# A change to a kernel

A Trainium2 kernel in Tile. Each change is traced through the code before it is run; then its result is given, and at the end why.

## The inputs

From the reference program:

~~~python
D_MODEL = 2048
BATCH = 1
SEQ = 256
DEPTH = 2
N_MIXERS = 2
N_SSD_LAYERS = (DEPTH + 1) // 2
N_DSA_LAYERS = DEPTH // 2
DN_ALPHA = (2.0 * DEPTH) ** 0.25
DN_BETA = (8.0 * DEPTH) ** -0.25
LN_EPS = 1e-5
RMS_EPS = 1e-6
SSD_EXPAND = 2
SSD_D_INNER = SSD_EXPAND * D_MODEL
SSD_HEAD_DIM = 64
SSD_N_HEADS = SSD_D_INNER // SSD_HEAD_DIM
SSD_N_GROUPS = 8
SSD_HEADS_PER_GROUP = SSD_N_HEADS // SSD_N_GROUPS
SSD_D_STATE = 128
SSD_D_CONV = 4
SSD_CHUNK = 256
SSD_CONV_DIM = SSD_D_INNER + 2 * SSD_N_GROUPS * SSD_D_STATE
SSD_IN_DIM = SSD_D_INNER + SSD_CONV_DIM + SSD_N_HEADS
SSD_NORM_GROUP = SSD_D_INNER // SSD_N_GROUPS
DSA_N_HEADS = 32
DSA_HEAD_DIM = 128
DSA_WIDTH = DSA_N_HEADS * DSA_HEAD_DIM
DSA_Q_RANK = 512
DSA_KV_RANK = 256
IDX_N_HEADS = 16
IDX_HEAD_DIM = 64
IDX_TOPK = 256
Q_BLOCK = 128
DSA_IN_DIM = DSA_Q_RANK + DSA_KV_RANK + IDX_HEAD_DIM + IDX_N_HEADS + DSA_WIDTH
kernel_name = 'hybrid_ssd_dsa_deepnorm'
~~~

The reference program's inputs, by name, type and shape:

~~~text
x: float32 [1, 256, 2048]
ssd_w_in: float32 [1, 2048, 10304]
ssd_conv_w: float32 [1, 4, 6144]
ssd_conv_b: float32 [1, 6144]
ssd_dt_bias: float32 [1, 64]
ssd_a_log: float32 [1, 64]
ssd_d_skip: float32 [1, 64]
ssd_norm_g: float32 [1, 4096]
ssd_w_out: float32 [1, 4096, 2048]
dsa_w_in: float32 [1, 2048, 4944]
dsa_q_norm_g: float32 [1, 512]
dsa_kv_norm_g: float32 [1, 256]
dsa_w_uq: float32 [1, 512, 4096]
dsa_w_uk: float32 [1, 32, 256, 128]
dsa_w_uv: float32 [1, 32, 256, 128]
dsa_w_idx_q: float32 [1, 512, 1024]
dsa_w_out: float32 [1, 4096, 2048]
ln_g: float32 [2, 2048]
ln_b: float32 [2, 2048]
~~~

## The kernel

This version passes the check below.

~~~python
import math
from contextlib import ExitStack
import concourse.bass as bass
import concourse.tile as tile
from concourse import mybir
from concourse.masks import make_identity
from concourse._compat import with_exitstack
F32 = mybir.dt.float32
F32R = mybir.dt.float32r
I32 = mybir.dt.int32
AF = mybir.ActivationFunctionType
ALU = mybir.AluOpType
PSUM = bass.MemoryType.PSUM
P = 128
T = 256
D = 2048
KT = D // P
NG = 8
NH1 = 64
NH2 = 32
NIX = 16
ALPHA = 4.0 ** 0.25
LN_EPS = 1e-5
RMS_EPS = 1e-6
ATT_SCALE = 128.0 ** -0.5
BIG = 1.5e38
GONE = -3.4e38
MAGIC = 1597463007.0
A2 = -(0.5 ** (1 / 3))
A1 = (-A2 / 2) ** (1 / 3)
A0 = -((A1 / 2) ** (1 / 3))
MAGIC1 = MAGIC + math.log2(-A0) * 2.0 ** 23 - 2.0 ** 31
PC_CONV = 0
PC_NORM = 240
PC_SKIP = 272
PC_LNG = 304
PC_LNB = 320
PC_QG = 336
PC_KVG = 340
PC_N = 342
RAW = 4
SPLIT = 4
DT_AT = 2
ON_ACT = 1
EARLY = 8
HELD = 6
LAST = 8
AHEAD = 4
class Unit:
    def __init__(self, src, width, pe):
        self.src, self.width, self.pe = src, width, pe
class Stream:
    def __init__(self, nc, wraw, whi, wlo):
        self.nc, self.wraw, self.whi, self.wlo = nc, wraw, whi, wlo
        self.units, self.starts, self.active = [], {}, []
        self.raws, self.parts, self.halfway = {}, {}, {}
        self.pos = self.ready = 0
        self.limit = 1 << 30
        self.homes = {}
    def add(self, src, width, pe):
        self.units.append(Unit(src, width, pe))
        return len(self.units) - 1
    def side(self, i, gen):
        self.starts.setdefault(i, []).append(gen)
    def load(self, i):
        if i < len(self.units):
            u = self.units[i]
            r = self.wraw.tile([P, 1024], F32, tag="raw", name=f"raw{i}")
            self.nc.sync.dma_start(r[:, :u.width], u.src)
            self.raws[i] = r
    def convert(self, i, eng, later=False):
        if i < len(self.units):
            w = self.units[i].width
            r = self.raws.pop(i)
            ph, pl = (self.homes[i],) * 2 if i in self.homes else (self.whi, self.wlo)
            h = ph.tile([P, 1024], F32R, tag="hi", name=f"hi{i}")
            l = pl.tile([P, 1024], F32R, tag="lo", name=f"lo{i}")
            self.nc.scalar.activation(h[:, :w], r[:, :w], AF.Copy)
            self.parts[i] = (h, l)
            self.halfway[i] = (l[:, :w], r[:, :w], h[:, :w].bitcast(F32))
        if not later:
            self.finish(i, eng)
    def finish(self, i, eng):
        if i in self.halfway:
            eng.tensor_sub(*self.halfway.pop(i))
        self.load(i + RAW)
    def start(self, i):
        assert i == self.ready
        self.convert(i, None, later=True)
        self.ready += 1
    def convert_to(self, end, eng=None):
        while self.ready < min(end, self.limit):
            self.convert(self.ready, eng or self.nc.vector)
            self.ready += 1
    def run(self, end):
        while self.pos < end:
            i = self.pos
            self.convert_to(i + SPLIT)
            self.units[i].pe(*self.parts.pop(i))
            self.active += [fn(*a) for fn, *a in self.starts.pop(i, [])]
            self.active = [g for g in self.active if next(g, self) is not self]
            self.pos += 1
    def drain(self):
        for g in self.active:
            for _ in g:
                pass
        self.active = []
@with_exitstack
def trunk_kernel(ctx: ExitStack, tc: tile.TileContext, x, xt, w1, wdt, dtp, prm, wo1,
                 wkv, wcq, wix, wg, wab, wo2, lnr, out):
    nc = tc.nc
    ctx.enter_context(tc.manual_schedule())
    cpool = ctx.enter_context(tc.tile_pool(name="cpool", bufs=1))
    big = ctx.enter_context(tc.tile_pool(name="big", bufs=1))
    wraw = ctx.enter_context(tc.tile_pool(name="wraw", bufs=RAW))
    whi = ctx.enter_context(tc.tile_pool(name="whi", bufs=SPLIT))
    wlo = ctx.enter_context(tc.tile_pool(name="wlo", bufs=SPLIT))
    dram = ctx.enter_context(tc.tile_pool(name="dram", bufs=1, space=bass.MemoryType.DRAM))
    p_acc = ctx.enter_context(tc.tile_pool(name="p_acc", bufs=3, space=PSUM))
    p_y = ctx.enter_context(tc.tile_pool(name="p_y", bufs=2, space=PSUM))
    p_m = ctx.enter_context(tc.tile_pool(name="p_m", bufs=2, space=PSUM))
    p_s = ctx.enter_context(tc.tile_pool(name="p_s", bufs=1, space=PSUM))
    st = Stream(nc, wraw, whi, wlo)
    v = nc.vector
    def acc_tile(name):
        return p_acc.tile([P, 512], F32, tag="acc", name=name)
    def y_tile(name):
        return p_y.tile([P, 512], F32, tag="y", name=name)
    def m_tile(name):
        return p_m.tile([P, 512], F32, tag="m", name=name)
    def s_tile(name):
        return p_s.tile([P, 512], F32, tag="s", name=name)
    xT = big.tile([P, KT, 2 * T], F32R, tag="A", name="xT")
    scr = big.tile([P, 8192], F32, tag="C", name="scr")
    xr = scr[:, 0:4096].rearrange("p (k t) -> p k t", k=KT)
    w_dt = scr[:, 4096:5120].rearrange("p (k c) -> p k c", k=KT)
    par = cpool.tile([P, PC_N], F32, tag="par", name="par")
    dtb = cpool.tile([NH1, 2], F32, tag="dtb", name="dtb")
    nc.gpsimd.dma_start(dtb, dtp)
    nc.gpsimd.dma_start(par, prm)
    ident = cpool.tile([P, P], F32, tag="ident", name="ident")
    make_identity(nc, ident)
    cmask = cpool.tile([P, 384], F32, tag="cmask", name="cmask")
    nc.gpsimd.memset(cmask, 1.0)
    for a, w in ((0, 256), (256, 128)):
        nc.gpsimd.affine_select(out=cmask[:, a:a + w], in_=cmask[:, a:a + w], pattern=[[1, w]],
                                compare_op=ALU.is_ge, fill=0.0, base=0, channel_multiplier=-1)
    sel = cpool.tile([P, 2, P], F32, tag="sel", name="sel")
    nc.gpsimd.memset(sel, 0.0)
    for k in range(2):
        nc.gpsimd.memset(sel[:, k, k:k + 1], 1.0 / 512.0)
    convh = cpool.tile([P, 240], F32, tag="convh", name="convh")
    yg = [big.tile([P, KT, 2 * T], F32R, tag="B", name="yg0"), None]
    def rsqrt(pool, dst, val, n, w, tag):
        t = pool.tile([n, w], F32, tag=tag, name=tag)
        v.tensor_scalar(dst.bitcast(I32), val.bitcast(I32), -0.5, MAGIC, op0=ALU.mult,
                        op1=ALU.add)
        for k in range(3):
            v.tensor_mul(t, dst, dst)
            v.scalar_tensor_tensor(t, t, -0.5, val, op0=ALU.mult, op1=ALU.mult)
            v.scalar_tensor_tensor(dst, t, 1.5, dst, op0=ALU.add, op1=ALU.mult)
    def rsqrt1_steps(dst, val, t):
        v.tensor_scalar(dst.bitcast(I32), val.bitcast(I32), -0.5, MAGIC1, op0=ALU.mult,
                        op1=ALU.add)
        for a in (A0, A1, A2):
            yield
            v.tensor_scalar(t, dst, dst, val, op0=ALU.mult, op1=ALU.mult)
            yield
            v.scalar_tensor_tensor(dst, t, -3.0 * a * a, dst, op0=ALU.add, op1=ALU.mult)
    def now(gen):
        for _ in gen:
            pass
    ssd = ExitStack()
    sp1 = ssd.enter_context(tc.tile_pool(name="sp1", bufs=1))
    sp2 = ssd.enter_context(tc.tile_pool(name="sp2", bufs=2))
    sp3 = ssd.enter_context(tc.tile_pool(name="sp3", bufs=3))
    acs_d = dram.tile([NH1, T], F32, tag="acs_d", name="acs_d")
    dtk = sp1.tile([P, 2, NH1], F32, tag="dtk", name="dtk")
    ask = sp1.tile([P, 2, NH1], F32, tag="ask", name="ask")
    p_dt = y_tile("p_dt")
    def small(k, n=T):
        return scr[0:NH1, 5120 + T * k:5120 + T * k + n]
    def dt_steps():
        x0, e, s, z, q, dtT, acs = (small(k) for k in range(7))
        an = small(7, 1)
        nc.scalar.activation(x0, p_dt[0:NH1, 0:T], AF.Identity, bias=dtb[:, 0:1])
        nc.scalar.activation(an, dtb[:, 1:2], AF.Exp)
        v.scalar_tensor_tensor(e, x0, -1.0, x0, op0=ALU.mult, op1=ALU.min)
        v.tensor_scalar_mul(an, an, -1.0)
        nc.scalar.activation(e, e, AF.Exp)
        v.tensor_scalar_add(s, e, 2.0)
        v.reciprocal(z, s)
        yield
        v.tensor_mul(s, e, z)
        v.tensor_mul(z, s, s)
        v.tensor_scalar_mul(q, z, 1.0 / 17.0)
        yield
        for c in (15, 13, 11, 9, 7, 5, 3):
            v.scalar_tensor_tensor(q, q, 1.0 / c, z, op0=ALU.add, op1=ALU.mult)
            if c in (11, 5):
                yield
        yield
        v.scalar_tensor_tensor(q, q, 1.0, s, op0=ALU.add, op1=ALU.mult)
        v.tensor_scalar_max(x0, x0, 0.0)
        v.scalar_tensor_tensor(dtT, q, 2.0, x0, op0=ALU.mult, op1=ALU.add)
        v.tensor_scalar_mul(x0, dtT, an)
        v.tensor_tensor_scan(acs, x0, x0, 0.0, ALU.add, ALU.bypass)
        nc.gpsimd.dma_start(acs_d, acs)
        yield
        yield
        pt = m_tile("p_dtt")
        for k, src in enumerate((dtT, acs)):
            for h in range(2):
                o = k * 128 + h * 64
                nc.tensor.transpose(pt[:, o:o + 64], src[:, h * P:(h + 1) * P],
                                    ident[0:NH1, 0:NH1])
        yield
        v.tensor_copy(dtk.rearrange("p a b -> p (a b)"), pt[:, 0:128])
        v.tensor_copy(ask.rearrange("p a b -> p (a b)"), pt[:, 128:256])
        yield
        yg[1] = big.tile([P, KT, 2 * T], F32R, tag="C", name="yg1")
        yield
    def stream_w(half, cell, name):
        def pe(h, l):
            if half == 0:
                cell["ps"] = acc_tile(name)
            ps, xs = cell["ps"], cell["x"][0]
            for k in range(8):
                kt = half * 8 + k
                nc.tensor.matmul(ps, h[:, k * P:(k + 1) * P], xs[:, kt, :], start=(kt == 0),
                                 stop=False, skip_group_check=True)
            for k in range(8):
                kt = half * 8 + k
                nc.tensor.matmul(ps[:, 0:T], l[:, k * P:(k + 1) * P], xs[:, kt, 0:T],
                                 start=False, stop=(kt == 15), skip_group_check=True)
        return pe
    def halves(dst, ps):
        nc.scalar.activation(dst, ps[:, T:2 * T], AF.Copy)
        yield
        v.tensor_add(dst, ps[:, 0:T], dst)
        yield
    G = [dict() for _ in range(NG)]
    MS = {}
    def conv_steps(g, kind, ci, cc, cell):
        ps = cell["ps"]
        acc = sp3.tile([P, T], F32, tag="cacc", name=f"ca{cc}")
        rw = sp3.tile([P, T], F32, tag="craw", name=f"cr{cc}")
        def w(k):
            return convh[:, cc * 5 + k:cc * 5 + k + 1]
        yield from halves(rw, ps)
        nc.scalar.activation(acc, rw, AF.Identity, scale=w(3), bias=w(4))
        yield
        for k in (2, 1, 0):
            d = 3 - k
            v.scalar_tensor_tensor(acc[:, d:], rw[:, :T - d], w(k), acc[:, d:],
                                   op0=ALU.mult, op1=ALU.add)
        yield
        nc.scalar.activation(rw, acc, AF.Tanh)
        yield
        if kind == "x":
            dst = sp2.tile([P, T], F32, tag="xs", name=f"xs{g}_{ci}", bufs=12)
        else:
            dst = sp1.tile([P, T], F32, tag=kind, name=f"{kind}{g}")
        v.scalar_tensor_tensor(dst, rw, 1.0, acc, op0=ALU.add, op1=ALU.mult)
        G[g][(kind, ci)] = dst
        yield
    def z_steps(g, ci, cell):
        ps = cell["ps"]
        zs = sp2.tile([P, T], F32, tag="zs", name=f"zs{g}_{ci}", bufs=4)
        yield from halves(zs, ps)
        th = sp3.tile([P, T], F32, tag="craw", name=f"zt{g}_{ci}")
        nc.scalar.activation(th, zs, AF.Tanh, scale=0.5)
        yield
        v.scalar_tensor_tensor(zs, th, 1.0, zs, op0=ALU.add, op1=ALU.mult)
        G[g][("z", ci)] = zs
        yield
    def cb_steps(g):
        pm = m_tile(f"cb{g}")
        b, c = G[g][("B", 0)], G[g][("C", 0)]
        nc.tensor.matmul(pm[:, 0:256], b[:, 0:P], c, start=True, stop=True)
        nc.tensor.matmul(pm[:, 256:384], b[:, P:T], c[:, P:T], start=True, stop=True)
        yield
        cm = sp2.tile([P, 384], F32, tag="cbm", name=f"cbm{g}")
        v.tensor_mul(cm, pm[:, 0:384], cmask)
        G[g]["cbm"] = cm
        yield
    def abc_steps(g, c):
        h = g * 8 + 2 * c
        a = sp3.tile([P, 2, T], F32, tag="abc", name=f"abc{h}")
        nc.gpsimd.dma_start(a, acs_d[h:h + 2, :].rearrange("(o h) t -> o h t", o=1)
                            .broadcast_to([P, 2, T]))
        G[g][("abc", c)] = a
        yield
    def m_steps(g, c):
        a = G[g].pop(("abc", c))
        es = []
        for k in range(2):
            hh = g * 8 + 2 * c + k
            e = sp3.tile([P, 384], F32, tag="E", name=f"E{hh}")
            for s, o in ((0, 0), (1, 256)):
                src, dst = a[:, k, s * P:T], e[:, o:o + T - s * P]
                if k < ON_ACT:
                    nc.scalar.activation(dst, src, AF.Relu, scale=-1.0, bias=ask[:, s, hh:hh + 1])
                else:
                    v.tensor_scalar(dst, src, ask[:, s, hh:hh + 1], 0.0,
                                    op0=ALU.subtract, op1=ALU.min)
            es.append(e)
        yield
        for k, e in enumerate(es):
            nc.scalar.activation(e, e, AF.Exp, scale=-1.0 if k < ON_ACT else 1.0)
        yield
        ms = []
        for k, e in enumerate(es):
            hh = g * 8 + 2 * c + k
            m = sp2.tile([P, 384], F32, tag="M", name=f"M{hh}", bufs=4)
            v.tensor_mul(m, e, G[g]["cbm"])
            ms.append(m)
        G[g][("M", c)] = ms
        yield
    def xst_steps(g, half):
        xsT = sp2.tile([P, 2, 2, P], F32, tag="xsT", name=f"xsT{g}_{half}")
        pm = m_tile(f"pxs{g}_{half}")
        for c in (0, 1):
            for s in (0, 1):
                o = (2 * s + c) * P
                nc.tensor.transpose(pm[:, o:o + P],
                                    G[g][("x", 2 * half + c)][:, s * P:(s + 1) * P], ident)
        yield
        h0 = g * 8 + 4 * half
        v.tensor_mul(xsT.rearrange("p s c (k q) -> p s (c k) q", k=2),
                     pm.rearrange("p (s h q) -> p s h q", s=2, h=4),
                     dtk[:, :, h0:h0 + 4].unsqueeze(3).broadcast_to([P, 2, 4, 64]))
        G[g][("xsT", half)] = xsT
        yield
    def y_steps(g, half):
        py = y_tile(f"y{g}_{half}")
        xsT = G[g][("xsT", half)]
        ms = [G[g].pop(("M", 2 * half + c)) for c in (0, 1)]
        for c in (0, 1):
            for s in (0, 1):
                ws = slice(s * 256, 256 + s * 128)
                for k in (0, 1):
                    ks = slice(64 * k, 64 * k + 64)
                    nc.tensor.matmul(py[ks, c * T + s * P:(c + 1) * T], xsT[:, s, c, ks],
                                     ms[c][k][:, ws], start=(c == 0 and s == 0),
                                     stop=(s == 1), skip_group_check=True)
        yield
        vts = [G[g][("x", 2 * half + c)] for c in (0, 1)]
        for c, vt in enumerate(vts):
            j = PC_SKIP + g * 4 + 2 * half + c
            v.scalar_tensor_tensor(vt, vt, par[:, j:j + 1], py[:, c * T:(c + 1) * T],
                                   op0=ALU.mult, op1=ALU.add)
            v.tensor_mul(vt, vt, G[g].pop(("z", 2 * half + c)))
        yield
        sqs = [sp2.tile([P, T], F32, tag="sq", name=f"sq{g}_{2 * half + c}", bufs=3)
               for c in (0, 1)]
        for vt, sq in zip(vts, sqs):
            nc.scalar.activation(sq, vt, AF.Square)
        yield
        if half == 0:
            nc.gpsimd.tensor_add(sqs[1], sqs[1], sqs[0])
            G[g]["sq"] = sqs[1]
            return
        for sq in sqs:
            nc.gpsimd.tensor_add(sq, sq, G[g].pop("sq"))
            G[g]["sq"] = sq
        yield
        yield
        yield
        b, k = divmod(g, 2)
        if k == 0:
            MS[b] = s_tile(f"ms{b}")
        nc.tensor.matmul(MS[b][:, 0:T], sel[:, k, :], sq, start=(k == 0), stop=(k == 1))
        yield
    def norm_steps(b):
        ms = sp1.tile([2, T], F32, tag="ms", name=f"msv{b}")
        nc.scalar.activation(ms, MS[b][0:2, 0:T], AF.Copy)
        md, rd = (dram.tile([2, T], F32, tag=t, name=f"{t}{b}") for t in ("ms_d", "rs_d"))
        nc.gpsimd.dma_start(md, ms)
        col = sp1.tile([P, 4], F32, tag="col", name=f"col{b}")
        rcl = sp1.tile([P, 4], F32, tag="rcl", name=f"rcl{b}")
        nc.gpsimd.dma_start(col, md.rearrange("g (q j) -> (g q) j", j=4))
        yield
        yield
        yield
        v.tensor_scalar_add(col, col, 4.0 * RMS_EPS)
        rsqrt(sp1, rcl, col, P, 4, "rq")
        nc.gpsimd.dma_start(rd.rearrange("g (q j) -> (g q) j", j=4), rcl)
        rb = sp1.tile([P, 2, T], F32, tag="rb", name=f"rbs{b}")
        nc.gpsimd.dma_start(rb, rd.rearrange("(o g) t -> o g t", o=1).broadcast_to([P, 2, T]))
        yield
        yield
        yield
        fts = {}
        for c in range(10):
            if c > 1:
                cc = 8 * b + c - 2
                dst = yg[cc // 16][:, cc % 16, :]
                v.tensor_sub(dst[:, T:2 * T], fts.pop(c - 2), dst[:, 0:T].bitcast(F32))
            if 0 < c < 9:
                cc = 8 * b + c - 1
                nc.scalar.activation(yg[cc // 16][:, cc % 16, 0:T], fts[c - 1], AF.Copy)
            if c < 8:
                g, cc = 2 * b + c // 4, 8 * b + c
                ft = fts[c] = sp3.tile([P, T], F32, tag="yf", name=f"yf{cc}")
                v.scalar_tensor_tensor(ft, G[g].pop(("x", c % 4)),
                                       par[:, PC_NORM + cc:PC_NORM + cc + 1],
                                       rb[:, c // 4, :], op0=ALU.mult, op1=ALU.mult)
            yield
            if b < 3:
                yield
    xcell = [xT]
    for g in range(NG):
        for kind, n in (("B", 1), ("C", 1), ("x", 4), ("z", 4)):
            for ci in range(n):
                cell = {"x": xcell}
                for half in range(2):
                    k = len(st.units)
                    i = st.add(w1[k], 1024, stream_w(half, cell, f"acc{k}"))
                if kind == "z":
                    st.side(i, (z_steps, g, ci, cell))
                else:
                    cc = {"x": g * 4 + ci, "B": 32 + g, "C": 40 + g}[kind]
                    st.side(i, (conv_steps, g, kind, ci, cc, cell))
    n_ssd = len(st.units)
    def out_proj(arr, act, name, evac, lead, tail, hold):
        cells = [{} for _ in range(4)]
        def mm(n, kb, h, l, half, part=None, cols=(0, 512), first=0):
            c0, c1 = cols
            ps = cells[n]["ps"][half][:, c0:c1] if part is None else part
            for k in range(2):
                kk = kb * 2 + k
                a = act[kk // 16][:, kk % 16, :]
                ah = a[:, half * P:(half + 1) * P]
                al = a[:, T + half * P:T + (half + 1) * P]
                hs, ls = h[:, k * 512 + c0:k * 512 + c1], l[:, k * 512 + c0:k * 512 + c1]
                nc.tensor.matmul(ps, ah, hs, start=(kk == 2 * first), stop=False)
                nc.tensor.matmul(ps, ah, ls, start=False, stop=False)
                nc.tensor.matmul(ps, al, hs, start=False, stop=(kk == 31))
        held = []
        def unit(n, kb):
            def pe(h, l):
                if kb == 0:
                    mk = (acc_tile, y_tile)[n % 2]
                    cells[n]["ps"] = [mk(f"{name}{n}_{j}") for j in range(2)]
                mm(n, kb, h, l, 0)
                if n == 3 and kb >= 16 - hold:
                    held.append((n, kb, h, l))
                    if kb == 15:
                        tail(cells[n], held, mm)
                else:
                    mm(n, kb, h, l, 1)
            i = st.add(arr[n * 16 + kb], 1024, pe)
            if kb == 15 and n < 3:
                for half in range(2):
                    st.side(i, (evac, n, half, cells[n]))
        for n in (0, 1):
            for kb in range(lead):
                unit(n, kb)
        for n in (0, 1):
            for kb in range(lead, 16):
                unit(n, kb)
        for n in (2, 3):
            for kb in range(16):
                unit(n, kb)
    L = {}
    def residual(n, half, cell):
        cs = slice(n * 512, (n + 1) * 512)
        rr = L["r"][:, half, cs]
        v.scalar_tensor_tensor(rr, L["x"][:, half, cs], ALPHA, cell["ps"][half],
                               op0=ALU.mult, op1=ALU.add)
        for k in range(2):
            v.bn_stats(L["st"][:, half, 2 * n + k, :], rr[:, k * T:(k + 1) * T])
        yield
    out_proj(wo1, yg, "o1_", residual, 12, lambda *a: L["tail1"](*a), HELD)
    n_o1 = len(st.units)
    st.limit = n_o1 + AHEAD
    st.side(DT_AT, (dt_steps,))
    for g in range(NG):
        u = 20 * g
        gap = 5 if g < 7 else 2
        st.side(u + 9, (cb_steps, g))
        st.side(u + 13, (xst_steps, g, 0))
        st.side(u + 18, (xst_steps, g, 1))
        for c in range(4):
            st.side(max(u + 5 + gap * c, 9 + c), (abc_steps, g, c))
            st.side(u + 13 + gap * c, (m_steps, g, c))
            if c % 2:
                st.side(u + 18 + max(gap * c, 2 * c), (y_steps, g, c // 2))
        if g % 2:
            st.side(u + 18 + gap * 3 + 7, (norm_steps, g // 2))
    def load_x(a, b):
        nc.sync.dma_start(xr[:, a:b, :], xt[:, a:b, :])
    def split_x(a, b):
        nc.scalar.activation(xT[:, a:b, 0:T], xr[:, a:b, :], AF.Copy)
        v.tensor_sub(xT[:, a:b, T:2 * T], xr[:, a:b, :], xT[:, a:b, 0:T].bitcast(F32))
    nc.sync.dma_start(w_dt, wdt)
    load_x(0, 2)
    load_x(2, 4)
    load_x(4, 8)
    load_x(8, 12)
    st.load(0)
    load_x(12, 16)
    for i in range(1, RAW):
        st.load(i)
    for kt in range(KT):
        nc.tensor.matmul(p_dt[0:NH1, 0:T], w_dt[:, kt, :], xr[:, kt, :],
                         start=(kt == 0), stop=(kt == KT - 1))
    split_x(0, 4)
    split_x(4, 8)
    split_x(8, 12)
    st.convert_to(1)
    split_x(12, 16)
    st.convert_to(2)
    v.tensor_scalar_mul(convh, par[:, PC_CONV:PC_CONV + 240], 0.5)
    st.run(n_ssd + 27)
    ssd.close()
    d1 = ctx.enter_context(tc.tile_pool(name="d1", bufs=1))
    between = ExitStack()
    wmore = between.enter_context(tc.tile_pool(name="wmore", bufs=6))
    for i in (-2, -1, 0, 1, 2, 3, 8, 9):
        st.homes[n_o1 + i] = wmore
    rx = big.tile([P, 4, D], F32, tag="A", name="rx")
    L["r"], L["x"] = rx[:, 0:2, :], rx[:, 2:4, :]
    x1f = [rx[:, 2 + k, 0:512].rearrange("p (j t) -> p j t", j=4) for k in range(2)]
    L["st"] = d1.tile([P, 2, 8, 6], F32, tag="st", name="st1")
    for n in range(2):
        cs = slice(n * 1024, (n + 1) * 1024)
        nc.gpsimd.dma_start(L["x"][:, :, cs], x[:, cs].rearrange("(h p) c -> p h c", p=P))
    x1_d = dram.tile([P, 2, D], F32, tag="x1_d", name="x1_d")
    def ln_stats(half):
        mv, rs, ve, t = (d1.tile([P, k], F32, tag=f"{t}{half}", name=f"{t}{half}")
                         for t, k in (("mv", 2), ("rs", 1), ("ve", 1), ("t", 1)))
        v.bn_aggr(mv, L["st"][:, half].rearrange("p a b -> p (a b)"))
        v.tensor_scalar_add(ve, mv[:, 1:2], LN_EPS)
        return mv, rs, rsqrt1_steps(rs, ve, t)
    X1 = []
    def stream_tok(kb, width, cell, name, held=None):
        def mm(kb, h, l, half):
            ps = cell["ps"][half][:, 0:width]
            for k in range(2):
                kt = kb * 2 + k
                ah = X1[0][:, kt, half * P:(half + 1) * P]
                al = X1[0][:, kt, T + half * P:T + (half + 1) * P]
                hs, ls = h[:, k * width:(k + 1) * width], l[:, k * width:(k + 1) * width]
                nc.tensor.matmul(ps, ah, hs, start=(kt == 0), stop=False)
                nc.tensor.matmul(ps, ah, ls, start=False, stop=False)
                nc.tensor.matmul(ps, al, hs, start=False, stop=(kt == 15))
        def pe(h, l):
            if kb == 0:
                cell["ps"] = [acc_tile(f"{name}{j}") for j in range(2)]
            mm(kb, h, l, 0)
            if held is None:
                mm(kb, h, l, 1)
                return
            held.append((kb, h, l))
            L["early"](kb)
            if len(held) == EARLY:
                for a in held:
                    mm(*a, 1)
                st.limit = 1 << 30
                st.convert_to(n_o1 + EARLY + 4)
        return pe
    GT = {}
    def gate_steps(h, cell):
        ps, d2 = cell["ps"], L["d2"]
        g = d2.tile([P, T], F32, tag="gate", name=f"gate{h}", bufs=12)
        yield from halves(g, ps)
        th = d2.tile([P, T], F32, tag="og", name=f"gth{h}", bufs=3)
        nc.scalar.activation(th, g, AF.Tanh, scale=0.5)
        yield
        v.scalar_tensor_tensor(g, th, 1.0, g, op0=ALU.add, op1=ALU.mult)
        GT[h] = g
        yield
    def add_gate(h):
        cell = {"x": xcell}
        for half in range(2):
            i = st.add(wg[h * 2 + half], 1024, stream_w(half, cell, f"g{h}"))
        st.side(i, (gate_steps, h, cell))
    A = {}
    def lat_norm(cell, width, g0, nt, name, dst):
        bs = d1.tile([P, 2, 6], F32, tag=name + "b", name=name + "b")
        mv = d1.tile([P, 2, 2], F32, tag=name + "m", name=name + "m")
        ss = d1.tile([P, 2], F32, tag=name + "s", name=name + "s")
        rs = d1.tile([P, 2], F32, tag=name + "r", name=name + "r")
        ps, tok = cell["ps"], A[name]
        for half in range(2):
            nc.scalar.activation(tok[:, half, :], ps[half][:, 0:tok.shape[2]], AF.Copy)
            v.bn_stats(bs[:, half], ps[half][:, 0:width])
        yield
        for half in range(2):
            v.bn_aggr(mv[:, half, :], bs[:, half])
        v.tensor_mul(ss, mv[:, :, 0], mv[:, :, 0])
        v.scalar_tensor_tensor(ss, ss, RMS_EPS, mv[:, :, 1], op0=ALU.add, op1=ALU.add)
        rsqrt(d1, rs, ss, P, 2, "sq")
        for half in range(2):
            v.tensor_scalar_mul(tok[:, half, 0:width], tok[:, half, 0:width], rs[:, half:half + 1])
        yield
        yield
        for q in range(nt // 2):
            pm = m_tile(f"{name}t{q}")
            for k in range(2):
                for half in range(2):
                    o = k * T + half * P
                    c = (2 * q + k) * P
                    nc.tensor.transpose(pm[:, o:o + P], tok[:, half, c:c + P], ident)
            yield
            for k in range(2):
                kt = 2 * q + k
                gs = par[:, g0 + kt:g0 + kt + 1]
                hi, lo = A[dst][:, kt, 0:T], A[dst][:, kt, T:2 * T]
                nc.scalar.activation(hi, pm[:, k * T:(k + 1) * T], AF.Copy, scale=gs)
                v.scalar_tensor_tensor(lo, pm[:, k * T:(k + 1) * T], gs, hi.bitcast(F32),
                                       op0=ALU.mult, op1=ALU.subtract)
            yield
    def kidx_steps(cell):
        yield
        tok, kd = A["kv"], A["kd"]
        v.tensor_scalar_mul(A["wi"], tok[:, :, 320:336], 0.25 * 0.125)
        for k in range(2):
            v.tensor_copy(kd[:, :, k * 64:(k + 1) * 64], tok[:, :, 256:320])
        yield
        yield
        pm = m_tile("kdt")
        for half in range(2):
            nc.tensor.transpose(pm[:, half * P:(half + 1) * P], kd[:, half, :], ident)
        yield
        v.tensor_copy(A["kp"], pm[:, 0:T])
        yield
    cells = {"kv": {}, "q": {}}
    held = []
    for kb in range(8):
        i = st.add(wcq[kb], 1024, stream_tok(kb, 512, cells["q"], "qp",
                                             held if kb < EARLY else None))
    st.side(i, (lat_norm, cells["q"], 512, PC_QG, 4, "q", "cqT"))
    for kb in range(8):
        i = st.add(wkv[kb], 672, stream_tok(kb, 336, cells["kv"], "kvp"))
    st.side(i, (lat_norm, cells["kv"], 256, PC_KVG, 2, "kv", "ckvT"))
    st.side(i, (kidx_steps, cells["kv"]))
    gates = iter(range(NH2))
    for _ in range(3):
        add_gate(next(gates))
    def idx_pe(q, cell):
        def pe(h, l):
            cell["ps"] = acc_tile(f"ix{q}")
            for k in range(2):
                ps = cell["ps"][:, k * T:(k + 1) * T]
                for kt in range(4):
                    o = (k * 4 + kt) * P
                    nc.tensor.matmul(ps, h[:, o:o + P], cqT[:, kt, 0:T], start=(kt == 0), stop=False)
                    nc.tensor.matmul(ps, h[:, o:o + P], cqT[:, kt, T:2 * T], start=False, stop=False)
                    nc.tensor.matmul(ps, l[:, o:o + P], cqT[:, kt, 0:T], start=False, stop=(kt == 3))
        return pe
    def idx_steps(q, cell):
        qx = A["qx"][:, q]
        nc.scalar.activation(qx.rearrange("p a b -> p (a b)"), cell["ps"], AF.Copy)
        yield
        yield
        kp = A["kp"]
        wi = A["wi"]
        sc = A["sc"]
        for k in range(2):
            c = 2 * q + k
            pj = y_tile(f"sa{c}"), m_tile(f"sb{c}")
            for a, w, b, n in ((P, T, 0, T), (0, P, T, P)):
                for j in range(2):
                    js = slice(64 * j, 64 * j + 64)
                    nc.tensor.matmul(pj[j][:, b:b + n], qx[js, k, a:w], kp[js, 0:n],
                                     start=True, stop=True, skip_group_check=True)
            yield
            for j in range(2):
                r = A["ra"][:, k, j * 384:(j + 1) * 384]
                nc.scalar.activation(r, pj[j][:, 0:384], AF.Relu)
            for j in range(2):
                r = A["ra"][:, k, j * 384:(j + 1) * 384]
                hd = 2 * c + j
                for a, b, n, h in ((128, 0, 256, 1), (0, 256, 128, 0)):
                    v.scalar_tensor_tensor(sc[:, a:a + n], r[:, b:b + n], wi[:, h, hd:hd + 1],
                                           sc[:, a:a + n], op0=ALU.mult, op1=ALU.add)
        yield
    def top_steps():
        sc = A["sc"]
        for k in range(8):
            for j, (a, b) in enumerate(((0, 128), (128, 384))):
                m8 = d2.tile([P, 8], F32, tag=f"m8{j}", name=f"m8_{k}_{j}")
                v.max(m8, sc[:, a:b])
                v.match_replace(sc[:, a:b], m8, sc[:, a:b], GONE)
            yield
        v.tensor_scalar(mb, sc, -3.2e38, -BIG, op0=ALU.is_gt, op1=ALU.mult)
        v.tensor_add(mb, mb, A["cb"])
        yield
    for q in range(4):
        cell = {}
        i = st.add(wix[q], 1024, idx_pe(q, cell))
        st.side(i, (idx_steps, q, cell))
    st.side(i + 5, (top_steps,))
    for _ in range(5):
        add_gate(next(gates))
    PR = {}
    def pair_a(p):
        def pe(h, l):
            pk, pv = acc_tile(f"k{p}"), acc_tile(f"v{p}")
            for k in range(2):
                ps = pk[:, k * T:(k + 1) * T]
                for ct in range(2):
                    o = ct * 256 + k * P
                    nc.tensor.matmul(ps, h[:, o:o + P], ckvT[:, ct, 0:T], start=(ct == 0), stop=False)
                    nc.tensor.matmul(ps, h[:, o:o + P], ckvT[:, ct, T:2 * T], start=False, stop=False)
                    nc.tensor.matmul(ps, l[:, o:o + P], ckvT[:, ct, 0:T], start=False, stop=(ct == 1))
            for s in range(2):
                ps = pv[:, s * T:(s + 1) * T]
                for ct in range(2):
                    o = 512 + ct * 256
                    ch = ckvT[:, ct, s * P:(s + 1) * P]
                    cl = ckvT[:, ct, T + s * P:T + (s + 1) * P]
                    nc.tensor.matmul(ps, ch, h[:, o:o + T], start=(ct == 0), stop=False)
                    nc.tensor.matmul(ps, ch, l[:, o:o + T], start=False, stop=False)
                    nc.tensor.matmul(ps, cl, h[:, o:o + T], start=False, stop=(ct == 1))
            PR[p] = {"pk": pk, "pv": pv}
        return pe
    def pair_b(p):
        def pe(h, l):
            pq = acc_tile(f"q{p}")
            for k in range(2):
                ps = pq[:, k * T:(k + 1) * T]
                for kt in range(4):
                    o = (k * 4 + kt) * P
                    nc.tensor.matmul(ps, h[:, o:o + P], cqT[:, kt, 0:T], start=(kt == 0), stop=False)
                    nc.tensor.matmul(ps, h[:, o:o + P], cqT[:, kt, T:2 * T], start=False, stop=False)
                    nc.tensor.matmul(ps, l[:, o:o + P], cqT[:, kt, 0:T], start=False, stop=(kt == 3))
            PR[p]["pq"] = pq
        return pe
    def evac_steps(p, names):
        for nm in names:
            t = d2.tile([P, 2, T], F32, tag="h" + nm, name=f"h{nm}{p}", bufs=3)
            nc.scalar.activation(t.rearrange("p a b -> p (a b)"), PR[p]["p" + nm], AF.Copy)
            PR[p][nm] = t
        yield
    def head_steps(h):
        p, k = divmod(h, 2)
        qT, kT, vv = PR[p]["q"][:, k, :], PR[p]["k"][:, k, :], PR[p]["v"]
        pl = y_tile(f"lg{h}")
        nc.tensor.matmul(pl[:, 0:128], qT[:, 0:P], kT[:, 0:P], start=True, stop=True)
        nc.tensor.matmul(pl[:, 128:384], qT[:, P:T], kT, start=True, stop=True)
        yield
        lg = d2.tile([P, 384], F32, tag="lg", name=f"lgs{h}")
        mx = d2.tile([P, 2], F32, tag="mx", name=f"mx{h}")
        sm = d2.tile([P, 2], F32, tag="sm", name=f"sm{h}")
        rn = d2.tile([P, 2], F32, tag="rn", name=f"rn{h}")
        parts = ((0, 0, 128), (1, 128, 384))
        for j, a, b in parts:
            v.tensor_tensor_reduce(out=lg[:, a:b], in0=pl[:, a:b], in1=mb[:, a:b],
                                   scale=-ATT_SCALE, scalar=3.0e38, op0=ALU.add, op1=ALU.min,
                                   accum_out=mx[:, j:j + 1])
        yield
        for j, a, b in parts:
            nc.scalar.activation(lg[:, a:b], lg[:, a:b], AF.Exp, scale=-1.0,
                                 bias=mx[:, j:j + 1], accum_out=sm[:, j:j + 1])
        yield
        v.reciprocal(rn, sm)
        for j, a, b in parts:
            v.tensor_scalar(lg[:, a:b], lg[:, a:b], rn[:, j:j + 1], 0.5,
                            op0=ALU.mult, op1=ALU.mult)
        yield
        yield
        pt = m_tile(f"pt{h}")
        for a in (0, 128, 256):
            nc.tensor.transpose(pt[:, a:a + 128], lg[:, a:a + 128], ident)
        yield
        prT = d2.tile([P, 384], F32, tag="prT", name=f"prT{h}")
        nc.scalar.activation(prT, pt[:, 0:384], AF.Copy)
        yield
        yield
        po = y_tile(f"o{h}")
        nc.tensor.matmul(po[:, 0:T], vv[:, 0, k * P:(k + 1) * P], prT[:, 0:256],
                         start=True, stop=False)
        nc.tensor.matmul(po[:, P:T], vv[:, 1, k * P:(k + 1) * P], prT[:, 256:384],
                         start=False, stop=True)
        yield
        og = d2.tile([P, T], F32, tag="og", name=f"og{h}", bufs=3)
        v.tensor_mul(og, po[:, 0:T], GT.pop(h))
        if h == 0:
            OG.append(big.tile([P, KT, 2 * T], F32R, tag="A", name="og0"))
        if h == 16:
            OG.append(big.tile([P, KT, 2 * T], F32R, tag="C", name="og1"))
        dst = OG[h // 16][:, h % 16, :]
        yield
        nc.scalar.activation(dst[:, 0:T], og, AF.Copy)
        yield
        v.tensor_sub(dst[:, T:2 * T], og, dst[:, 0:T].bitcast(F32))
        yield
    OG = []
    left = NH2 - 8
    for p in range(NH2 // 2):
        src = wab[2 * p]
        i = st.add(wab[2 * p], 1024, pair_a(p))
        st.side(i, (evac_steps, p, ("k", "v")))
        i = st.add(wab[2 * p + 1], 1024, pair_b(p))
        st.side(i, (evac_steps, p, ("q",)))
        st.side(i + 2, (head_steps, 2 * p))
        st.side(i + 5, (head_steps, 2 * p + 1))
        n = (left * (p + 1)) // 16 - (left * p) // 16
        for _ in range(n):
            add_gate(next(gates))
    n_heads = len(st.units)
    def residual2(n, half, cell):
        cs = slice(n * 512, (n + 1) * 512)
        rr = L["r"][:, half, cs]
        v.scalar_tensor_tensor(rr, rr, ALPHA, cell["ps"][half], op0=ALU.mult, op1=ALU.add)
        for k in range(2):
            v.bn_stats(L["st"][:, half, 2 * n + k, :], rr[:, k * T:(k + 1) * T])
        yield
    out_proj(wo2, OG, "o2_", residual2, 13, lambda *a: L["tail2"](*a), LAST)
    pts = {}
    def normed(half, between=()):
        mv, rs, steps = ln_stats(half)
        for step in between:
            next(step, None)
            next(steps, None)
        now(steps)
        for step in between:
            now(step)
        if half == 0:
            for n in range(4):
                s = L["r"][:, half, n * 512:(n + 1) * 512]
                v.tensor_scalar(s, s, mv[:, 0:1], rs, op0=ALU.subtract, op1=ALU.mult)
            return
        nm = d1.tile([P, 1], F32, tag="nm", name="nm")
        v.scalar_tensor_tensor(nm, mv[:, 0:1], -1.0, rs, op0=ALU.mult, op1=ALU.mult)
        for n in range(4):
            s = L["r"][:, half, n * 512:(n + 1) * 512]
            if n % 2:
                nc.scalar.activation(s, s, AF.Identity, scale=rs, bias=nm)
            else:
                v.tensor_scalar(s, s, mv[:, 0:1], rs, op0=ALU.subtract, op1=ALU.mult)
    def turn(half, q):
        pts[half, q] = pm = (m_tile, m_tile, s_tile, y_tile)[q](f"x1t{half}{q}")
        for j in range(4):
            kt = 4 * q + j
            nc.tensor.transpose(pm[:, j * P:(j + 1) * P], L["r"][:, half, kt * P:(kt + 1) * P],
                                ident)
    def put(half, q):
        t = x1f[q % 2]
        for j in range(4):
            kt = 4 * q + j
            gs, bs = (par[:, c + kt:c + kt + 1] for c in (PC_LNG, PC_LNB))
            nc.scalar.activation(t[:, j, :], pts[half, q][:, j * P:(j + 1) * P], AF.Identity,
                                 scale=gs, bias=bs)
        hi, lo = (X1[0][:, 4 * q:4 * q + 4, o + half * P:o + (half + 1) * P] for o in (0, T))
        if q < 2:
            v.tensor_copy(hi, t)
        else:
            nc.scalar.activation(hi, t, AF.Copy)
        yield
        v.tensor_sub(lo, t, hi.bitcast(F32))
    def tail1(cell, held, mm):
        now(residual(3, 0, cell))
        normed(0)
        X1.append(big.tile([P, KT, 2 * T], F32R, tag="B", name="x1T"))
        xcell[0] = X1[0]
        for a in held[:4]:
            mm(*a, 1)
        turn(0, 0)
        turn(0, 1)
        mm(*held[4], 1)
        turn(0, 2)
        turn(0, 3)
        mm(*held[5], 1)
        st.limit = n_o1 + EARLY + 2
        st.convert_to(n_o1 + AHEAD)
        now(put(0, 0))
        now(put(0, 1))
        st.convert_to(n_o1 + AHEAD + 1)
        now(residual(3, 1, cell))
        st.convert_to(n_o1 + 6)
        p2, p3 = put(0, 2), put(0, 3)
        def split():
            st.start(n_o1 + 6)
            st.start(n_o1 + 7)
            yield
            st.finish(n_o1 + 6, v)
        normed(1, (p2, p2, p3, p3, split()))
        st.finish(n_o1 + 7, v)
    def early(kb):
        if kb == 6:
            turn(1, 0)
            turn(1, 1)
            now(put(1, 0))
            now(put(1, 1))
        elif kb == 7:
            turn(1, 2)
            turn(1, 3)
            now(put(1, 2))
            now(put(1, 3))
            st.convert_to(n_o1 + EARLY + 2)
    L.update(tail1=tail1, early=early)
    st.run(n_o1)
    st.drain()
    sC = big.tile([P, 8192], F32, tag="C", name="sC")
    o = [0]
    def area(*shape):
        n = math.prod(shape)
        t = sC[:, o[0]:o[0] + n]
        o[0] += n
        if len(shape) == 2:
            t = t.rearrange("p (a b) -> p a b", a=shape[0])
        elif len(shape) == 3:
            t = t.rearrange("p (a b c) -> p a b c", a=shape[0], b=shape[1])
        return t
    A.update(kv=area(2, 336), q=area(2, 512), wi=area(2, NIX), kd=area(2, P),
             kp=area(T), qx=area(4, 2, T), ra=area(2, 768), sc=area(384),
             cb=area(384))
    nc.gpsimd.memset(A["cb"], 0.0)
    for a, w, b in ((0, 128, 0), (128, 256, 128)):
        nc.gpsimd.affine_select(out=A["cb"][:, a:a + w], in_=A["cb"][:, a:a + w],
                                pattern=[[-1, w]], compare_op=ALU.is_ge, fill=-BIG, base=b,
                                channel_multiplier=1)
    nc.gpsimd.tensor_copy(A["sc"], A["cb"])
    st.run(n_o1 + EARLY)
    nc.gpsimd.dma_start(x1_d, L["r"])
    st.run(n_o1 + EARLY + 2)
    between.close()
    lat = ctx.enter_context(tc.tile_pool(name="lat", bufs=1))
    ckvT = lat.tile([P, 2, 2 * T], F32R, tag="ckvT", name="ckvT")
    cqT = lat.tile([P, 4, 2 * T], F32R, tag="cqT", name="cqT")
    A.update(ckvT=ckvT, cqT=cqT)
    mb = lat.tile([P, 384], F32, tag="mb", name="mb")
    heads = ExitStack()
    d2 = L["d2"] = heads.enter_context(tc.tile_pool(name="d2", bufs=2))
    def x1_steps():
        for n in range(4):
            cs = slice(n * 512, (n + 1) * 512)
            gb = [d2.tile([P, 512], F32, tag=t, name=f"gb{n}_{t}", bufs=3) for t in ("hk", "hq")]
            for k in range(2):
                nc.gpsimd.dma_start(gb[k], lnr[k:k + 1, cs].broadcast_to([P, 512]))
            yield
            for op, w in ((v.tensor_mul, gb[0]), (v.tensor_add, gb[1])):
                for half in range(2):
                    r = L["r"][:, half, cs]
                    yield
                    op(r, r, w)
    def last(cell, held, mm):
        r, sts = L["r"], L["st"]
        def mean(half):
            mv, rs, ve, t = (d1.tile([P, k], F32, tag=f"{a}{half}", name=f"{a}{half}")
                             for a, k in (("mv", 2), ("rs", 1), ("ve", 1), ("t", 1)))
            v.bn_aggr(mv, sts[:, half].rearrange("p a b -> p (a b)"))
            v.tensor_scalar_add(ve, mv[:, 1:2], LN_EPS)
            return mv, rs, rsqrt1_steps(rs, ve, t)
        def cut(half, n):
            cs = slice(n * 512, (n + 1) * 512)
            return r[:, half, cs], gbf[:, 0, cs], gbf[:, 1, cs]
        def center(half, n, mv):
            s, g, _ = cut(half, n)
            v.scalar_tensor_tensor(s, s, mv[:, 0:1], g, op0=ALU.subtract, op1=ALU.mult)
        def scale(half, n, rs):
            s, _, b = cut(half, n)
            v.scalar_tensor_tensor(s, s, rs, b, op0=ALU.mult, op1=ALU.add)
            cs = slice(n * 512, (n + 1) * 512)
            nc.sync.dma_start(out[half * P:(half + 1) * P, cs], s)
        def normed2(half):
            mv, rs, steps = mean(half)
            for n in range(4):
                next(steps, None)
                next(steps, None)
                center(half, n, mv)
            now(steps)
            for n in range(4):
                scale(half, n, rs)
        part = m_tile("part")
        k = len(held) - 4
        for a in held[:k]:
            mm(*a, 1)
        for a in held[k:]:
            mm(*a, 1, cols=(0, 256))
        for a in held[k:]:
            mm(*a, 1, part=part[:, 0:256], cols=(256, 512), first=held[k][1])
        c3 = r[:, 1, 1536:2048]
        now(residual2(3, 0, cell))
        normed2(0)
        v.scalar_tensor_tensor(c3, c3, ALPHA, cell["ps"][1], op0=ALU.mult, op1=ALU.add)
        v.bn_stats(sts[:, 1, 6, :], c3[:, 0:256])
        v.tensor_add(c3[:, 256:512], c3[:, 256:512], part[:, 0:256])
        v.bn_stats(sts[:, 1, 7, :], c3[:, 256:512])
        normed2(1)
    L["tail2"] = last
    st.run(n_heads)
    fin = big.tile([P, 4, D], F32, tag="B", name="fin")
    L["r"], gbf = fin[:, 0:2, :], fin[:, 2:4, :]
    nc.gpsimd.dma_start(fin[:, 0:2, :], x1_d)
    st.side(n_heads + 7, (x1_steps,))
    nc.gpsimd.dma_start(gbf, lnr[2:4, :].rearrange("(o h) t -> o h t", o=1).broadcast_to([P, 2, D]))
    st.run(n_heads + 40)
    heads.close()
    wmore = ctx.enter_context(tc.tile_pool(name="wlast", bufs=4))
    for i in range(len(st.units) - 4, len(st.units)):
        st.homes[i] = wmore
    st.run(len(st.units))
    st.drain()
def _arrays(i):
    import numpy as np
    def blocks(w, cols):
        k, n = w.shape
        w = w.reshape(k // 256, 2, P, n // cols, cols).transpose(3, 0, 2, 1, 4)
        return w.reshape(-1, P, 2 * cols)
    def columns(w):
        n = w.shape[1]
        return w.reshape(2, 8, P, n // P, P).transpose(3, 0, 2, 1, 4).reshape(-1, P, 1024)
    def chan(a):
        a = a.reshape((-1, P) + a.shape[1:])
        return np.swapaxes(a, 0, 1).reshape(P, -1)
    x = i["x"].reshape(T, D)
    w_in = i["ssd_w_in"][0]
    z, xs, bc = w_in[:, :4096], w_in[:, 4096:8192], w_in[:, 8192:10240]
    order = []
    for g in range(NG):
        order += [bc[:, g * P:(g + 1) * P], bc[:, 1024 + g * P:1024 + (g + 1) * P],
                  xs[:, g * 512:(g + 1) * 512], z[:, g * 512:(g + 1) * 512]]
    conv = np.concatenate([i["ssd_conv_w"][0].T, i["ssd_conv_b"][0][:, None]], 1)
    prm = np.concatenate([
        chan(conv), chan(i["ssd_norm_g"][0]), chan(np.repeat(i["ssd_d_skip"][0], 64)),
        chan(i["ln_g"][0]), chan(i["ln_b"][0]), chan(i["dsa_q_norm_g"][0]),
        chan(i["dsa_kv_norm_g"][0])], 1)
    d_in = i["dsa_w_in"][0]
    def pairs(w, nk):
        return w.reshape(nk, P, 16, 256).transpose(2, 1, 0, 3)
    uk, uv = (i[n][0].transpose(1, 0, 2).reshape(256, 4096) for n in ("dsa_w_uk", "dsa_w_uv"))
    wa = np.concatenate([pairs(uk, 2).reshape(16, P, 512), pairs(uv, 2).reshape(16, P, 512)], 2)
    wb = i["dsa_w_uq"][0].reshape(4, P, 16, 2, P).transpose(2, 1, 3, 0, 4).reshape(16, P, 1024)
    wix = i["dsa_w_idx_q"][0].reshape(4, P, 4, 2, P).transpose(2, 1, 3, 0, 4).reshape(4, P, 1024)
    return {
        "x": x,
        "xt": x.T.reshape(KT, P, T).transpose(1, 0, 2),
        "w1": columns(np.concatenate(order, 1)),
        "wdt": w_in[:, 10240:].reshape(KT, P, NH1).transpose(1, 0, 2),
        "dtp": np.stack([i["ssd_dt_bias"][0], i["ssd_a_log"][0]], 1),
        "prm": prm,
        "wo1": blocks(i["ssd_w_out"][0], 512),
        "wkv": blocks(d_in[:, 512:848], 336),
        "wcq": blocks(d_in[:, :512], 512),
        "wix": wix,
        "wg": columns(d_in[:, 848:]),
        "wab": np.stack([wa, wb], 1).reshape(32, P, 1024),
        "wo2": blocks(i["dsa_w_out"][0], 512),
        "lnr": np.concatenate([i["ln_g"][0:1], i["ln_b"][0:1], i["ln_g"][1:2], i["ln_b"][1:2]], 0),
    }
def kernel(**inputs):
    import numpy as _np
    import concourse.bacc as _bacc
    import concourse.tile as _tile
    from concourse import mybir as _mybir
    from concourse.bass_utils import run_bass_kernel_spmd as _run
    nc = _bacc.Bacc("TRN2", target_bir_lowering=False, num_devices=1)
    arrays, args = {}, []
    for name, a in _arrays({k: _np.asarray(a) for k, a in inputs.items()}).items():
        a = _np.ascontiguousarray(a)
        arrays[f"in_{name}_dram"] = a
        args.append(nc.dram_tensor(f"in_{name}_dram", a.shape, _mybir.dt.from_np(a.dtype), kind="ExternalInput").ap())
    args.append(nc.dram_tensor("out_0_dram", (T, D), _mybir.dt.float32, kind="ExternalOutput").ap())
    with _tile.TileContext(nc) as tc:
        trunk_kernel(tc, *args)
    r = _run(nc, [arrays], core_ids=[0])
    return r.results[0]["out_0_dram"].reshape(1, T, D)
~~~

## The check

Each version is built for the chip and then run in the instruction-level simulator with its race detector on. The run must end, and the outputs must be finite and agree with the reference within bounds. A version can fail by a data race, a semaphore race, a deadlock, NaN or inf, wrong values, a read of memory that it has not written, or a refusal by the build. The simulator fills memory that was never written with NaN and refuses most reads of bytes that still belong to an earlier tile. Tile gives a tile its slot at its first write; tiles of one tag take their slots in the order in which the code first writes them, while other ready work may be reordered; a deadlock over slots is found when the kernel is built. The race detector takes semaphore waits and drains, with what follows from them, as order. Queue order serves between TensorE's matmuls and transposes, except in the row-tile case below; on another engine it does not order a compute instruction's write after an earlier compute instruction's read, whatever the distance. It also counts as data races, when nothing orders them, two engines on one PSUM bank and 32-partition quadrant, reads included; two matmuls from different row tiles of one tiling mode into one bank and quadrant; and two Pool instructions in which different Q7 cores both read or both write the same 16 partitions, the cores being counted from each operand's start partition. A wait on an engine's compute instruction covers its earlier compute instructions. Most reads of SBUF or PSUM bytes last written under another tensor's name are refused, padding included.

## Change 1, to the kernel above

~~~diff
--- before.py
+++ after.py
@@ -266,7 +266,7 @@
         yield
     def z_steps(g, ci, cell):
         ps = cell["ps"]
-        zs = sp2.tile([P, T], F32, tag="zs", name=f"zs{g}_{ci}", bufs=4)
+        zs = sp2.tile([P, T], F32, tag="zs", name=f"zs{g}_{ci}", bufs=5)
         yield from halves(zs, ps)
         th = sp3.tile([P, T], F32, tag="craw", name=f"zt{g}_{ci}")
         nc.scalar.activation(th, zs, AF.Tanh, scale=0.5)
@@ -296,7 +296,7 @@
         es = []
         for k in range(2):
             hh = g * 8 + 2 * c + k
-            e = sp3.tile([P, 384], F32, tag="E", name=f"E{hh}")
+            e = sp2.tile([P, 384], F32, tag="M", name=f"M{hh}", bufs=9)
             for s, o in ((0, 0), (1, 256)):
                 src, dst = a[:, k, s * P:T], e[:, o:o + T - s * P]
                 if k < ON_ACT:
@@ -309,13 +309,9 @@
         for k, e in enumerate(es):
             nc.scalar.activation(e, e, AF.Exp, scale=-1.0 if k < ON_ACT else 1.0)
         yield
-        ms = []
-        for k, e in enumerate(es):
-            hh = g * 8 + 2 * c + k
-            m = sp2.tile([P, 384], F32, tag="M", name=f"M{hh}", bufs=4)
-            v.tensor_mul(m, e, G[g]["cbm"])
-            ms.append(m)
-        G[g][("M", c)] = ms
+        for e in es:
+            v.tensor_mul(e, e, G[g]["cbm"])
+        G[g][("M", c)] = es
         yield
     def xst_steps(g, half):
         xsT = sp2.tile([P, 2, 2, P], F32, tag="xsT", name=f"xsT{g}_{half}")
@@ -332,45 +328,41 @@
                      dtk[:, :, h0:h0 + 4].unsqueeze(3).broadcast_to([P, 2, 4, 64]))
         G[g][("xsT", half)] = xsT
         yield
-    def y_steps(g, half):
-        py = y_tile(f"y{g}_{half}")
-        xsT = G[g][("xsT", half)]
-        ms = [G[g].pop(("M", 2 * half + c)) for c in (0, 1)]
-        for c in (0, 1):
+    def y_steps(g):
+        pys = [y_tile(f"y{g}_{half}") for half in range(2)]
+        for c in range(4):
+            py, o = pys[c // 2], (c % 2) * T
+            xsT, m = G[g][("xsT", c // 2)], G[g].pop(("M", c))
             for s in (0, 1):
                 ws = slice(s * 256, 256 + s * 128)
                 for k in (0, 1):
                     ks = slice(64 * k, 64 * k + 64)
-                    nc.tensor.matmul(py[ks, c * T + s * P:(c + 1) * T], xsT[:, s, c, ks],
-                                     ms[c][k][:, ws], start=(c == 0 and s == 0),
+                    nc.tensor.matmul(py[ks, o + s * P:o + T], xsT[:, s, c % 2, ks],
+                                     m[k][:, ws], start=(c % 2 == 0 and s == 0),
                                      stop=(s == 1), skip_group_check=True)
         yield
-        vts = [G[g][("x", 2 * half + c)] for c in (0, 1)]
-        for c, vt in enumerate(vts):
-            j = PC_SKIP + g * 4 + 2 * half + c
-            v.scalar_tensor_tensor(vt, vt, par[:, j:j + 1], py[:, c * T:(c + 1) * T],
-                                   op0=ALU.mult, op1=ALU.add)
-            v.tensor_mul(vt, vt, G[g].pop(("z", 2 * half + c)))
-        yield
-        sqs = [sp2.tile([P, T], F32, tag="sq", name=f"sq{g}_{2 * half + c}", bufs=3)
-               for c in (0, 1)]
-        for vt, sq in zip(vts, sqs):
-            nc.scalar.activation(sq, vt, AF.Square)
-        yield
-        if half == 0:
-            nc.gpsimd.tensor_add(sqs[1], sqs[1], sqs[0])
-            G[g]["sq"] = sqs[1]
-            return
-        for sq in sqs:
-            nc.gpsimd.tensor_add(sq, sq, G[g].pop("sq"))
-            G[g]["sq"] = sq
+        total = None
+        for half in range(2):
+            vts = [G[g][("x", 2 * half + c)] for c in (0, 1)]
+            for c, vt in enumerate(vts):
+                j = PC_SKIP + g * 4 + 2 * half + c
+                v.scalar_tensor_tensor(vt, vt, par[:, j:j + 1],
+                                       pys[half][:, c * T:(c + 1) * T], op0=ALU.mult, op1=ALU.add)
+                v.tensor_mul(vt, vt, G[g].pop(("z", 2 * half + c)))
+            yield
+            for c, vt in enumerate(vts):
+                sq = sp2.tile([P, T], F32, tag="sq", name=f"sq{g}_{2 * half + c}", bufs=3)
+                nc.scalar.activation(sq, vt, AF.Square)
+                if total is not None:
+                    nc.gpsimd.tensor_add(sq, sq, total)
+                total = sq
         yield
         yield
         yield
         b, k = divmod(g, 2)
         if k == 0:
             MS[b] = s_tile(f"ms{b}")
-        nc.tensor.matmul(MS[b][:, 0:T], sel[:, k, :], sq, start=(k == 0), stop=(k == 1))
+        nc.tensor.matmul(MS[b][:, 0:T], sel[:, k, :], total, start=(k == 0), stop=(k == 1))
         yield
     def norm_steps(b):
         ms = sp1.tile([2, T], F32, tag="ms", name=f"msv{b}")
@@ -485,10 +477,9 @@
         for c in range(4):
             st.side(max(u + 5 + gap * c, 9 + c), (abc_steps, g, c))
             st.side(u + 13 + gap * c, (m_steps, g, c))
-            if c % 2:
-                st.side(u + 18 + max(gap * c, 2 * c), (y_steps, g, c // 2))
+        st.side(u + 17 + gap * 3, (y_steps, g))
         if g % 2:
-            st.side(u + 18 + gap * 3 + 7, (norm_steps, g // 2))
+            st.side(u + 18 + gap * 3 + 6, (norm_steps, g // 2))
     def load_x(a, b):
         nc.sync.dma_start(xr[:, a:b, :], xt[:, a:b, :])
     def split_x(a, b):
~~~

### Trace

1. The hunks in order.
 - `zs`: bufs 4 to 5, tile `[P, T]` F32.
 - `m_steps`: `e` moves from sp3 tag "E" (default 3 bufs, `[P, 384]`) to sp2 tag "M" with bufs=9. The separate `m` tile goes, and `tensor_mul(e, e, cbm)` works in place.
 - `y_steps`: one generator per group. It takes two `y` PSUM tiles, pops four M pairs, and keeps a running `total` of squares (tag "sq", 3 bufs) for the MS matmul.
 - Schedule: one `(y_steps, g)` at `u + 17 + gap * 3`; `norm_steps` at `+6` instead of `+7`.

2. M slots. With u = 20g and gap 5, `m_steps` begin at u+13, u+18, u+23 and u+28, each first-writing two tiles, eight in all. The next group's begin at u+33. Could a ninth or tenth tile need a slot whose reader is emitted later? `y_steps` begins at u+32, and its first step emits every matmul that reads the eight. For g=0: M at 13, 18, 23, 28, y at 32, next M at 33. For g=3: y at 92, next M at 93. For g=6: y at 152, and g=7 (gap 2) has M at 153, 155, 157, 159 with y at 163. Every reader precedes its reuse, so no slot cycle arises here.

3. Is `G[g][("M", 3)]` stored before the pop? `m_steps` at u+28 does the subtract, u+29 the Exp, u+30 the multiply and the store; the pop is at u+32. For g=7: 159, then 161, against 163. xsT half 1 is stored at u+19 and read at u+32; xsT's two slots are rewritten from u+34. For g=7 they are rewritten at 154, against y of g=6 at 152. Closed by `st.side(u + 17 + gap * 3, (y_steps, g))`.

4. In-place mask. `v.tensor_mul(e, e, G[g]["cbm"])` reads the output of the ACT Exp and overwrites it exactly. Tile orders VectorE after ACT, and the PE read after VectorE. cbm has 2 bufs and is written at u+10 and u+30; the last mask use for the group is u+30, on the other buffer. `e` covers columns 0:256 and 256:384 completely, so no unwritten bytes are read.

5. `y` PSUM. Both tiles are first written in group order, c=0 then c=2, and are read by VectorE at u+33 and u+34. The next pair comes at u+52. For g=7 the reads are at 164 and 165; `out_proj` n=1 takes both slots at unit 160+12 = 172. `p_dt` was read by `dt_steps` near unit 2. All inside bufs=2.

6. Accumulation. Does the new start expression lose a partial sum? `start=(c % 2 == 0 and s == 0)` fires once per half for each k. k=0 writes partitions 0:64 and k=1 writes 64:128, which are different quadrants. The Trainium skill's PSUM page says a first matmul clears the bits of the bank over the quadrants written. Columns 256:512 therefore overwrite at c odd, s=0, then columns `o+128:o+256` accumulate at s=1. The halves lie in different banks. Contraction is over all 128 partitions, so no row tiles differ. The values hold.

7. zs. Writes begin at u+13, 15, 17, 19; the next group's at u+33, 35, 37, 39. With five slots, u+35 reuses z0 (read at u+33), u+37 reuses z1 (u+33), u+39 reuses z2 (u+34). For g=7, z3 begins at 159 and is stored at 162, before the pops at 164 and 165.

8. Squares. The half 0 squares are emitted at u+34 together with half 1's VectorE work; the half 1 squares at u+35. sq3 takes sq0's slot, which the first Pool add has released. In the next group sq0 takes sq1's slot (released by the second add), and sq2 takes sq3's slot, read by the matmul at u+38. The sum is sq0+sq1+sq2+sq3. Each Pool add uses all 128 partitions from 0, so each core stays on its own 16.

9. MS and norm. The `ms` matmul falls at u+38 and `norm_steps` begins at u+39 for odd g. For g=7: 163+6 = 169 against 170. MS[b] for an even group is written with start, then the odd group stops it. The norm reads x tiles one unit earlier than before (g=1: u+45 onward), after y's last write to them at u+34. xs reuse is at u+50 while the 12-back tile is read at u+45. For b=3 the loop runs over 176..185; out_proj first reads kk=24 at 184, against writes of cc=24 at 177 and 178, and kk=31 at 187 against 185. The writes all precede `ssd.close()` after unit 186.

10. SBUF growth. E goes away: -3*1536 = -4608. M grows by 5*1536 = 7680. zs grows by 1024. Net +4096 B per partition, so the sum is needed for the SSD phase, with each slot padded to 32 B.
 - big: A, B, C at 32768 each = 98304.
 - cpool: par 1376, dtb 32, ident 512, cmask 1536, sel 1024, convh 960 = 5440.
 - wraw, whi, wlo: 3 * 4 * 4096 = 49152.
 - sp1: dtk 512, ask 512, B 1024, C 1024, ms 1024, col 32, rcl 32, rq 32, rb 2048 = 6240.
 - sp2: xs 12288, zs 5120, cbm 3072, M 13824, xsT 4096, sq 3072 = 41472.
 - sp3: cacc 3072, craw 3072, abc 6144, yf 3072 = 15360.
 Running total: 98304, 103744, 152896, 159136, 200608, 215968 B.

11. Limit. The Trainium skill's SBUF page gives 224 KiB active per partition less 16 KiB of DMA descriptor scratch, about 208 KiB, which is 229376 - 16384 = 212992 B. The earlier version totals 215968 - 4096 = 211872 B, 1120 B under. The changed one is 2976 B over. Could any counted pool be closed during this phase? `ssd.close()` comes only after `st.run(n_ssd + 27)`, and sp1, sp2, sp3 and the weight pools are open together until then. d1 and wmore open later and are not in the sum.

12. Does a later phase of the passing code contradict that limit? The heads phase holds 152896, d1 about 1000, lat 13824, and d2 40256 (gate 12288, og 3072, hk/hv/hq 18432, lg 3072, prT 3072, small 320): about 208000 B, under 212992. The between phase, with wmore at 49152, is about 203000 B. No phase of the passing version exceeds the limit, so the sums agree with it.

13. Weighing. Order, slots, PSUM flags and values all close. The one fault found is space: the SSD pools together with the resident pools ask for 215968 B against 212992 B, met at build before any instruction runs. The residual doubt is the exact usable size, which is given as approximate. The forecast is a build refusal for lack of SBUF space.

Verdict before the run: the build refuses it (chance of passing: 17 in 100).

### Result

The version was refused by the build.

~~~text
ValueError: Not enough space for pool "sp3" with 15 kb per partition, max_allocated=0 in MemoryType.SB. There was 11.9375 kb per partition left
  Pool allocated at kernel.py:176
  line 1052, in kernel: trunk_kernel(tc, *args)
~~~

## Trying a fix

Steps 10 and 11 found this: "sp3" asks for 15 kb with 11.9375 kb left, a 3136 B gap, where step 11 counted 2976. A repair must free more; M's ninth slot, the second cbm and the third yf hold nothing that order needs, and zs keeps its five.

~~~diff
--- before.py
+++ after.py
@@ -281,5 +281,5 @@
         nc.tensor.matmul(pm[:, 256:384], b[:, P:T], c[:, P:T], start=True, stop=True)
         yield
-        cm = sp2.tile([P, 384], F32, tag="cbm", name=f"cbm{g}")
+        cm = sp2.tile([P, 384], F32, tag="cbm", name=f"cbm{g}", bufs=1)
         v.tensor_mul(cm, pm[:, 0:384], cmask)
         G[g]["cbm"] = cm
@@ -297,5 +297,5 @@
         for k in range(2):
             hh = g * 8 + 2 * c + k
-            e = sp2.tile([P, 384], F32, tag="M", name=f"M{hh}", bufs=9)
+            e = sp2.tile([P, 384], F32, tag="M", name=f"M{hh}", bufs=8)
             for s, o in ((0, 0), (1, 256)):
                 src, dst = a[:, k, s * P:T], e[:, o:o + T - s * P]
@@ -395,5 +395,5 @@
             if c < 8:
                 g, cc = 2 * b + c // 4, 8 * b + c
-                ft = fts[c] = sp3.tile([P, T], F32, tag="yf", name=f"yf{cc}")
+                ft = fts[c] = sp3.tile([P, T], F32, tag="yf", name=f"yf{cc}", bufs=2)
                 v.scalar_tensor_tensor(ft, G[g].pop(("x", c % 4)),
                                        par[:, PC_NORM + cc:PC_NORM + cc + 1],
~~~

sp2 shrinks by 3072 B and sp3 by 1024 B, so sp3 asks for 14 kb against 14.9375 kb. Eight M tiles are read at u+32, before u+33 reuses them. At u+30 the last mask product precedes the next cbm write, since its generator is older in the list. Each yf write follows the subtraction that frees its slot. A hidden slot cycle among the engines is the remaining risk. Chance of passing: 86 in 100.

The patched version passed the check.

The pass confirms that the pools fit and that eight M slots, one `cbm` and two `yf` close without a deadlock or race in the simulator; the patched version was not run on a chip. It cures the fault, freeing 4096 B against 3136. Given up are room to fill the next mask tile or `ft` early, and the ninth M slot. No hunk was tested alone.

## Why change 1 failed

The deciding rule is that the pools open together must fit in one partition; it comes from the builder's message, while the Trainium skill's SBUF page gives only about 208 KiB usable. Before the change, three "E" and four "M" buffers kept this phase inside the limit with 960 B spare by the builder's figures. The net growth of 4096 B used that up.

On a chip. The build refuses this version, so no program exists and nothing reaches a chip.

The trace in hindsight. Steps 10 and 11 decided it, by the true cause. Step 11 is false in two margins: "2976 B over" is 3136 B by the message (15360 - 12224), and "1120 B under" is 960 B. The trace's own sum before `sp3`, 200608 B, would leave 12384 B against 212992, 160 B more than the builder reported. Where those 160 B lie, in the limit or in the sum, the message does not show. The net growth recounts correctly, and so do the schedule units, with one exception: step 5 puts the next pair of `y` tiles at u+52, but after group 6 it comes at 163, which is u+43. That is still after the reads at 153 and 154, so the step's conclusion stands. The refusal shows that the version does not fit, but it leaves the exact usable size of step 13's doubt open by the same 160 B. The order and slot findings of steps 2 to 9 could not be tested by the refused build; the patched version's pass agrees with them, though with eight M slots instead of nine and one `cbm` instead of two.

To carry over. When a change adds a tag, enlarges its tiles or raises its `bufs`, sum every pool open in that phase in bytes and compare with the usable partition size; a removed tag can be outweighed by the deeper one.
